# A change to a kernel

A Trainium2 kernel in Tile. Each change is traced through the code before it is run; then its result is given, and at the end why.

## The reference

~~~python
import jax, jax.numpy as jnp
from jax import lax
import numpy as np
D_MODEL = 1024
BATCH = 1
SEQ = 2048
DEPTH = 1
N_META = 16
BLOCK = 128
PAD = BLOCK - N_META
HEAD_DIM = 64
SB_HEADS = 8
SB_WIDTH = SB_HEADS * HEAD_DIM
SWA_Q_HEADS = 16
SWA_KV_HEADS = 2
SWA_GROUP = SWA_Q_HEADS // SWA_KV_HEADS
SWA_WIDTH = SWA_Q_HEADS * HEAD_DIM
SWA_KV_WIDTH = SWA_KV_HEADS * HEAD_DIM
WINDOW = 128
ROPE_THETA = 10000.0
RMS_EPS = 1e-6
SPLITS = (SB_WIDTH, SB_WIDTH, SB_WIDTH, SWA_WIDTH, SWA_KV_WIDTH, SWA_KV_WIDTH, SB_WIDTH, SWA_WIDTH, D_MODEL, D_MODEL)
IN_COLS = sum(SPLITS)
kernel_name = "hybrid_stickbreak_swa_sink_gated"
def rms_norm(x, g):
    xf = x.astype(jnp.float32)
    y = xf * lax.rsqrt(jnp.mean(xf * xf, axis=-1, keepdims=True) + RMS_EPS)
    return (y * g.astype(jnp.float32)).astype(x.dtype)
def rope(x, pos):
    half = HEAD_DIM // 2
    inv = ROPE_THETA ** (-jnp.arange(half, dtype=jnp.float32) / half)
    ang = pos.astype(jnp.float32)[:, None] * inv[None, :]
    cos = jnp.cos(ang)[None, :, None, :]
    sin = jnp.sin(ang)[None, :, None, :]
    x1 = x[..., :half].astype(jnp.float32)
    x2 = x[..., half:].astype(jnp.float32)
    out = jnp.concatenate([x1 * cos - x2 * sin, x2 * cos + x1 * sin], axis=-1)
    return out.astype(x.dtype)
def stick_breaking_attention(q, k, v, valid):
    B, L, H, d = q.shape
    scale = d ** -0.5
    outs = []
    for blk in range(L // BLOCK):
        q0 = blk * BLOCK
        end = q0 + BLOCK
        z = jnp.einsum('bqhd,bkhd->bhqk', q[:, q0:end], k[:, :end],
                       preferred_element_type=jnp.float32) * scale
        t = q0 + jnp.arange(BLOCK)
        s = jnp.arange(end)
        mask = (s[None, :] < t[:, None]) & valid[None, :end]
        log_beta = jax.nn.log_sigmoid(z)
        log_1m = jnp.where(mask, log_beta - z, 0.0)
        rev = lax.cumsum(log_1m, axis=3, reverse=True)
        suffix = jnp.concatenate([rev[..., 1:], jnp.zeros_like(rev[..., :1])], axis=-1)
        w = jnp.where(mask, jnp.exp(log_beta + suffix), 0.0)
        outs.append(jnp.einsum('bhqk,bkhd->bqhd', w.astype(v.dtype), v[:, :end]))
    return jnp.concatenate(outs, axis=1)
def sliding_window_sink_attention(q, k, v, sinks, valid):
    B, L, Hq, d = q.shape
    nb = L // BLOCK
    scale = d ** -0.5
    qb = q.reshape(B, nb, BLOCK, SWA_KV_HEADS, SWA_GROUP, d)
    def band(t):
        tb = t.reshape(B, nb, BLOCK, SWA_KV_HEADS, d)
        prev = jnp.pad(tb[:, :-1], ((0, 0), (1, 0), (0, 0), (0, 0), (0, 0)))
        return jnp.concatenate([prev, tb], axis=2)
    kb, vb = band(k), band(v)
    vblk = valid.reshape(nb, BLOCK)
    kvalid = jnp.concatenate([jnp.pad(vblk[:-1], ((1, 0), (0, 0)), constant_values=False), vblk], axis=1)
    scores = jnp.einsum('bnqhgd,bnkhd->bnhgqk', qb, kb,
                        preferred_element_type=jnp.float32) * scale
    diff = (BLOCK + jnp.arange(BLOCK))[:, None] - jnp.arange(2 * BLOCK)[None, :]
    mask = ((diff >= 0) & (diff < WINDOW))[None] & kvalid[:, None, :]
    scores = jnp.where(mask[None, :, None, None], scores, -jnp.inf)
    sink = sinks.astype(jnp.float32).reshape(SWA_KV_HEADS, SWA_GROUP)[None, None, :, :, None, None]
    sink = jnp.broadcast_to(sink, scores.shape[:-1] + (1,))
    probs = jax.nn.softmax(jnp.concatenate([scores, sink], axis=-1), axis=-1)[..., :-1]
    o = jnp.einsum('bnhgqk,bnkhd->bnqhgd', probs.astype(v.dtype), vb)
    return o.reshape(B, L, Hq * d)
def setup_inputs(seed: int = 0) -> dict:
    key = jax.random.key(seed)
    ks = jax.random.split(key, 10)
    f32 = jnp.float32
    x = jax.random.normal(ks[0], (BATCH, SEQ, D_MODEL), f32)
    meta_tokens = jax.random.normal(ks[1], (N_META, D_MODEL), f32)
    norm_gain = 1.0 + 0.02 * jax.random.normal(ks[2], (DEPTH, D_MODEL), f32)
    w_in = jax.random.normal(ks[3], (DEPTH, D_MODEL, IN_COLS), f32) * D_MODEL ** -0.5
    w_branch_sb = jax.random.normal(ks[4], (DEPTH, SB_WIDTH, D_MODEL), f32) * SB_WIDTH ** -0.5
    w_branch_swa = jax.random.normal(ks[5], (DEPTH, SWA_WIDTH, D_MODEL), f32) * SWA_WIDTH ** -0.5
    w_out = jax.random.normal(ks[6], (DEPTH, D_MODEL, D_MODEL), f32) * D_MODEL ** -0.5
    attn_sinks = jax.random.normal(ks[7], (DEPTH, SWA_Q_HEADS), f32)
    final_norm_gain = 1.0 + 0.02 * jax.random.normal(ks[8], (D_MODEL,), f32)
    return {"x": x, "meta_tokens": meta_tokens, "norm_gain": norm_gain, "w_in": w_in,
            "w_branch_sb": w_branch_sb, "w_branch_swa": w_branch_swa, "w_out": w_out,
            "attn_sinks": attn_sinks, "final_norm_gain": final_norm_gain}
def reference(x, meta_tokens, norm_gain, w_in, w_branch_sb, w_branch_swa, w_out, attn_sinks, final_norm_gain):
    B = x.shape[0]
    meta = jnp.broadcast_to(meta_tokens[None].astype(x.dtype), (B, N_META, D_MODEL))
    pad = jnp.zeros((B, PAD, D_MODEL), x.dtype)
    h = jnp.concatenate([pad, meta, x], axis=1)
    L = h.shape[1]
    idx = jnp.arange(L)
    valid = idx >= PAD
    pos = idx - PAD
    offsets = [int(o) for o in np.cumsum(SPLITS)[:-1]]
    for l in range(DEPTH):
        xn = rms_norm(h, norm_gain[l])
        proj = xn @ w_in[l]
        sb_q, sb_k, sb_v, sw_q, sw_k, sw_v, sb_z, sw_z, g_sb, g_sw = jnp.split(proj, offsets, axis=-1)
        o_sb = stick_breaking_attention(sb_q.reshape(B, L, SB_HEADS, HEAD_DIM),
                                        sb_k.reshape(B, L, SB_HEADS, HEAD_DIM),
                                        sb_v.reshape(B, L, SB_HEADS, HEAD_DIM), valid).reshape(B, L, SB_WIDTH)
        q = rope(sw_q.reshape(B, L, SWA_Q_HEADS, HEAD_DIM), pos)
        k = rope(sw_k.reshape(B, L, SWA_KV_HEADS, HEAD_DIM), pos)
        o_sw = sliding_window_sink_attention(q, k, sw_v.reshape(B, L, SWA_KV_HEADS, HEAD_DIM),
                                             attn_sinks[l], valid)
        y_sb = (o_sb * jax.nn.silu(sb_z)) @ w_branch_sb[l]
        y_sw = (o_sw * jax.nn.silu(sw_z)) @ w_branch_swa[l]
        merged = jax.nn.sigmoid(g_sb) * y_sb + jax.nn.sigmoid(g_sw) * y_sw
        h = h + merged @ w_out[l]
    return rms_norm(h, final_norm_gain)[:, BLOCK:]
_drawn_inputs = setup_inputs
def setup_inputs(seed=0):
    import zlib
    import numpy as np
    out = dict(_drawn_inputs(seed))
    spreads = {}
    factors = {'meta_tokens': 4.942, 'norm_gain': 8.0, 'attn_sinks': 8.0, 'final_norm_gain': 3.0}
    for name, (base, spread) in spreads.items():
        noise = np.random.default_rng([zlib.crc32(name.encode()), seed]).standard_normal(out[name].shape)
        drawn = base * np.exp(spread * noise) if base else spread * noise
        out[name] = __import__('jax').numpy.asarray(drawn.astype(out[name].dtype))
    for name, factor in factors.items():
        out[name] = (out[name] * factor).astype(out[name].dtype)
    return out
~~~

## The kernel

This version passes the check below. Parts that the changes do not touch are left out, as marked.

~~~python
from contextlib import ExitStack
import concourse.bass as bass
import concourse.tile as tile
from concourse import mybir
from concourse._compat import with_exitstack
F32 = mybir.dt.float32
F32R = mybir.dt.float32r
I32 = mybir.dt.int32
AF = mybir.ActivationFunctionType
ALU = mybir.AluOpType
AX = mybir.AxisListType
PSUM = bass.MemoryType.PSUM
DRAM = bass.MemoryType.DRAM
P = 128
D = 1024
KT = D // P
SEQ = 2048
NM = 16
GT = 512
RW = GT + NM
NB = SEQ // P
EPS = 1e-6
LT = 5
XS = 4
QB = 4
MID = 3
XP = (3, 7)
HS = True
SR = 1.05
ULAG = 3
AB = 6
QW = 6.0
C_SBQ, C_SBK, C_SBV, C_SWQ, C_SWK, C_SWV, C_SBZ, C_SWZ, C_GSB, C_GSW = (
    0, 512, 1024, 1536, 2560, 2688, 2816, 3328, 4352, 5376)
def f32(ap):
    return ap.bitcast(F32)
@with_exitstack
def tile_kernel(ctx, tc, x, xt, meta, metat, gain, w_in, w_sb, w_sw, w_out, sinks, fgain,
                cost, sint, ident_c, sel_c, out):
    nc = tc.nc
    V, A, G, T = nc.vector, nc.scalar, nc.gpsimd, nc.tensor
    def DMA(dst, src):
        nc.sync.dma_start(*(t.bitcast(F32) if t.dtype == F32R else t for t in (dst, src)))
    ctx.enter_context(tc.manual_schedule(engines={mybir.EngineType.PE}))
    cp = ctx.enter_context(tc.tile_pool(name="const", bufs=1, side="left"))
    dp = ctx.enter_context(tc.tile_pool(name="dram", bufs=1, space=DRAM))
    pp = ctx.enter_context(tc.tile_pool(name="ps", bufs=1, space=PSUM))
    def ps(tag):
        return pp.tile([P, 512], F32, tag=tag, name="ps_" + tag, bufs={"g": 2, "z": 2, "zm": 1, "t": 2, "o": 1}[tag])
    A.preload_act_table_set("natural_log_exp_and_others")
    ident = cp.tile([P, P], F32, name="ident")
    DMA(ident, ident_c)
    gn = cp.tile([P, KT], F32, name="gn")
    DMA(gn, gain.rearrange("o (k p) -> p (o k)", p=P))
    sel = cp.tile([P, 2, P], I32, name="sel")
    skb = cp.tile([P, 16], F32, name="skb")
    def late_consts():
        for i in range(2):
            DMA(sel[:, i, :], sel_c)
        DMA(skb, sinks.to_broadcast([P, 16]))
    vm = cp.tile([P, 4, 2, P], F32R, name="vm")
    wm = [cp.tile([P, GT], F32R, name=f"wm{i}") for i in range(2)]
    vn = cp.tile([P, 4], F32, name="vn")
    vf = cp.tile([P, 16], F32, name="vf")
    mx = cp.tile([P, KT, 48], F32R, name="mx")
    for t in (vm, mx):
        V.memset(f32(t), 0.0)
    def dram(name, shape, dt=F32):
        return dp.tile(shape, dt, tag=name, name=name)
    qd = [[dram(f"qd{p}_{g}", [2, P, GT], F32R) for g in range(4)] for p in range(4)]
    kd = [[dram(f"kd{p}_{g}", [2, P, GT + (NM if g == 3 else 0)], F32R) for g in range(4)] for p in range(4)]
    vd = [[dram(f"vd{p}_{g}", [2, P, 4, P], F32R) for g in range(4)] for p in range(4)]
    zs = [[dram(f"zs{p}_{g}", [P, GT]) for g in range(4)] for p in range(4)]
    zw = [[dram(f"zw{p}_{g}", [P, GT]) for g in range(4)] for p in range(8)]
    gs = [[dram(f"gs{p}_{g}", [P, GT]) for g in range(4)] for p in range(8)]
    gw = [[dram(f"gw{p}_{g}", [P, GT]) for g in range(4)] for p in range(8)]
    od = [[dram(f"od{p}_{g}", [P, GT]) for g in range(4)] for p in range(4)]
    ow = [[dram(f"ow{p}_{g}", [P, GT]) for g in range(4)] for p in range(8)]
    ksv = dram("ksv", [P, 4, P], F32R)
    vsv = dram("vsv", [P, 2 * P], F32R)
    vsplit, hsplit = [False], [True]
    def split(h, l, src):
        if hsplit[0]:
            A.copy(h, src)
        else:
            G.tensor_scalar(h, src, 1.0, 1.0, op0=ALU.mult, op1=ALU.mult)
        (V if vsplit[0] else G).tensor_tensor(l, src, f32(h), op=ALU.subtract)
    def evac_split(h, l, acc, scale=1.0):
        A.activation(h, acc, AF.Copy, scale=scale)
        V.scalar_tensor_tensor(l, acc, scale, f32(h), op0=ALU.mult, op1=ALU.subtract)
    def rsqrt(r, ssq, pool, mid=lambda: None):
        V.tensor_scalar(ssq, ssq, 1.0 / D, EPS, op0=ALU.mult, op1=ALU.add)
        A.activation(r, ssq, AF.Ln)
        A.activation(r, r, AF.Exp, scale=-0.5)
        mid()
        t = pool.tile([P, 4], F32, tag="nwt", name="nwt", bufs=2)[:r.shape[0], :r.shape[1]]
        V.tensor_tensor(t, r, r, op=ALU.mult)
        V.tensor_tensor(t, t, ssq, op=ALU.mult)
        V.tensor_scalar(t, t, -0.5, 1.5, op0=ALU.mult, op1=ALU.add)
        V.tensor_tensor(r, r, t, op=ALU.mult)
    clock = [0.0]
    def weave(main, side, ratio, credit=0.0):
        for c in main:
            clock[0] += c
            credit = min(credit + c * ratio, 6.0)
            while credit > 0:
                n = next(side, None)
                if n is None:
                    credit = float("-inf")
                    break
                if n == 0:
                    credit = 0.0
                    break
                credit -= n
        return credit
    def chain(*gens):
        for g in gens:
            yield from g
    def drain(*gens):
        for _ in chain(*gens):
            pass
    wp = ctx.enter_context(tc.tile_pool(name="w", bufs=1, side="right"))
    kept = {}
    put_off, ready = [], {}
    def load(c0, w=w_in):
        raw = wp.tile([P, KT, P], F32, tag="raw", name="raw", bufs=2)[:, :w.shape[2], :]
        DMA(raw, w[c0 // P])
        return raw
    def weights(c0, w=w_in, raw=None):
# ... lines 130 to 132 left out
        wh, wl = (wp.tile([P, KT, P], F32R, tag=t, name=t, bufs=3)[:, :n, :] for t in ("wh", "wl"))
        key = w.name, c0
        if key in kept:
            for t, k in zip((wh, wl), kept.pop(key)):
                DMA(t, k)
            return wh, wl
        raw = load(c0, w) if raw is None else raw
        split(wh, wl, raw)
        kept[key] = [dram(f"{t}_{w.name}_{c0}", [P, n, P], F32R) for t in "hl"]
        for t, k in zip((wh, wl), kept[key]):
            if put_off is None:
                DMA(k, t)
            else:
                put_off.append((k, t))
        return wh, wl
    cst = ExitStack()
    def rings():
        lp = cst.enter_context(tc.tile_pool(name="cl", bufs=1, side="left"))
        return lambda dt=F32R: lp.tile([P, GT], dt, tag="L", name="ringl", bufs=32)
    def gated(src, zz, k, g, ring, stg):
        a, b = stg(), stg()
        DMA(a, src[k][g])
        DMA(b, zz[k][g])
        V.tensor_tensor(a, a, b, op=ALU.mult)
        h, l = ring(), ring()
        A.copy(h, a)
        V.tensor_tensor(l, a, f32(h), op=ALU.subtract)
        return h, l
    def finish(ringl, osw, first):
        cp = cst.enter_context(tc.tile_pool(name="wb", bufs=1, side="right"))
        banks = iter(range(1 << 30))
        def bank():
            return ps("gzt"[next(banks) % 3])
        def ringr(dt=F32R):
            return cp.tile([P, GT], dt, tag="R", name="ringr", bufs=32)
        def small(tag, bufs):
            return cp.tile([P, GT], F32, tag=tag, name=tag, bufs=bufs)
        fg = cp.tile([P, D], F32, name="fg")
        DMA(fg, fgain.to_broadcast([P, D]))
        def project(acc, ws, ox):
            nk = len(ox)
            for k in range(nk):
                (wh, wl), (h, l) = ws, ox[k]
                T.matmul(acc, lhsT=wh[:, k, :], rhs=h, start=k == 0, stop=False)
                T.matmul(acc, lhsT=wh[:, k, :], rhs=l, start=False, stop=False)
                T.matmul(acc, lhsT=wl[:, k, :], rhs=h, start=False, stop=k == nk - 1)
        for half, groups in enumerate(halves):
            part, merged, wo = {}, {}, {}
            def out_weights(k, ch):
                raw = small("a", AB)
                DMA(raw, w_out[0, k * P:(k + 1) * P, ch * GT:(ch + 1) * GT])
                h, l = wo[k, ch] = ringr(), ringr()
                A.copy(h, raw)
                V.tensor_tensor(l, raw, f32(h), op=ALU.subtract)
# ... lines 187 to 189 left out
            for d, g in order:
                if d == 4 and g == groups[0]:
                    osb = {(k, g): gated(od, zs, k, g, ringr, lambda: small("a", AB)) for g in groups for k in range(4)}
                if d not in ws_of:
                    ws_of[d] = first if half == d == 0 else weights(d * P, w_sw)
                ws = ws_of[d]
                acc = bank()
                project(acc, ws, [osw[k, g] for k in range(8)])
                gt = small("gt", 3)
# ... lines 199 to 201 left out
            for d in range(8):
                ws = weights(d * P, w_sb)
                for g in groups:
                    acc = bank()
                    project(acc, ws, [osb[k, g] for k in range(4)])
                    gt = small("gt", 3)
# ... lines 208 to 214 left out
            for g in groups:
                for t0 in range(0, 4, 2):
                    res, ssq = {}, {}
                    end = (half, g, t0) == (1, groups[1], 2)
                    for ch in range(2):
                        cs = slice(ch * GT, (ch + 1) * GT)
                        for t in (t0, t0 + 1):
                            row = g * GT + t * P
                            if ch == 0:
                                res[t] = cp.tile([P, D], F32, tag="xr", name="res", bufs=3)
                                DMA(res[t], x[row:row + P, :])
                            acc = bank()
                            ts = slice(t * P, (t + 1) * P)
                            for k in range(KT):
# ... lines 229 to 234 left out
                            sq = cp.tile([P, GT], mybir.dt.bfloat16, tag="a", name="sq", bufs=AB)
                            if ch == 0:
                                ssq[t] = cp.tile([P, 2], F32, tag="ssq", name="ssq2", bufs=4)
                            A.activation(sq, r, AF.Square, accum_out=ssq[t][:, ch:ch + 1])
                            if end and t == 3:
                                V.tensor_tensor(r, r, fg[:, cs], op=ALU.mult)
                                if ch == 0:
                                    s0 = cp.tile([P, 1], F32, tag="rs", name="rs2", bufs=4)
# ... lines 243 to 246 left out
                    for t in (t0, t0 + 1):
                        row = g * GT + t * P
                        if end and t == 3:
                            s1 = ssq[t][:, 1:2]
                            rs, u = (cp.tile([P, 1], F32, tag="rs", name="rs2", bufs=4) for _ in range(2))
# ... lines 252 to 264 left out
                        rs = cp.tile([P, 1], F32, tag="rs", name="rs2", bufs=4)
# ... lines 266 to 273 left out
            osw = osw2
    fst = ExitStack()
    xp = fst.enter_context(tc.tile_pool(name="x", bufs=1, side="right"))
    tp = fst.enter_context(tc.tile_pool(name="tmp", bufs=1, side="right"))
    xh, xl = {}, {}
    def tmp(dt=F32, rows=P):
        return tp.tile([rows, GT], dt, tag="tmp", name="tmp", bufs=7)
    def ring_x(dt=F32):
        return tp.tile([P, GT], dt, tag="xs", name="xs", bufs=XS)
    def sums():
        return tp.tile([P, 2, 4], F32, tag="ssq", name="ssq", bufs=3)
    def squares(src, rows, n):
        ssq = sums()
        for i in range(n):
            for f in range(2):
                t = ring_x()
                DMA(t[:rows], src[i * rows:(i + 1) * rows, f * GT:(f + 1) * GT])
                A.activation(t[:rows], t[:rows], AF.Square, accum_out=ssq[:rows, f, i:i + 1])
        return ssq
    def scales(ssq, rows, n, tag="rs", mid=lambda: None):
        V.tensor_tensor(ssq[:rows, 0, :n], ssq[:rows, 0, :n], ssq[:rows, 1, :n], op=ALU.add)
        rs = tp.tile([P, 4], F32, tag=tag, name="rs", bufs=2)
        rsqrt(rs[:rows, :n], ssq[:rows, 0, :n], tp, mid)
        return rs
    def spread(rs, rows, n):
        acc = ps("t")
        for i in range(n):
            T.transpose(acc[:, i * rows:(i + 1) * rows], rs[:rows, i:i + 1].to_broadcast([rows, P]), ident[:rows, :rows])
        return acc[:, :n * rows]
    def group_scales(g, tag="rs"):
        return scales(squares(x[g * GT:(g + 1) * GT, :], P, 4), P, 4, tag)
    def scale_rows(rs, rb=None):
        if rb is None:
            rb = tp.tile([P, GT], F32, tag="rb", name="rb", bufs=1)
        A.copy(rb, spread(rs, P, 4))
        return rb
    def x_tiles(key, n):
        xh[key] = xp.tile([P, KT, GT], F32R, tag=f"xh{n}", name="xh")
        xl[key] = xp.tile([P, KT, GT], F32R, tag=f"xl{n}", name="xl")
    def normal(g, k, t, rb):
        V.scalar_tensor_tensor(t, t, gn[:, k:k + 1], rb, op0=ALU.mult, op1=ALU.mult)
        A.copy(xh[g][:, k, :], t)
        yield
        V.tensor_tensor(xl[g][:, k, :], t, f32(xh[g][:, k, :]), op=ALU.subtract)
    def prep(g, rs):
        x_tiles(g, g % 2)
        rb = scale_rows(rs)
        for k in range(KT):
            t = ring_x()
            DMA(t, xt[g, k])
            drain(normal(g, k, t, rb))
    def prep_meta(rs):
        t = ring_x()[:, :KT * NM].rearrange("p (k t) -> p k t", k=KT)
        DMA(t, metat.rearrange("(k p) t -> p k t", p=P))
        rows = spread(rs, NM, 1)
        V.tensor_tensor(t, t, gn.unsqueeze(2).to_broadcast([P, KT, NM]), op=ALU.mult)
        V.tensor_tensor(t, t, rows.unsqueeze(1).to_broadcast([P, KT, NM]), op=ALU.mult)
        yield
        A.copy(mx[:, :, 0:NM], t)
        V.tensor_tensor(mx[:, :, 32:], t, f32(mx[:, :, 0:NM]), op=ALU.subtract)
    def gemm(acc, w, g, pm=None):
        wh, wl = w
        for k in range(KT):
            T.matmul(acc, lhsT=wh[:, k, :], rhs=xh[g][:, k, :], start=k == 0, stop=False)
            T.matmul(acc, lhsT=wh[:, k, :], rhs=xl[g][:, k, :], start=False, stop=False)
            T.matmul(acc, lhsT=wl[:, k, :], rhs=xh[g][:, k, :], start=False, stop=k == KT - 1)
            if k < KT - 1 or pm is not None:
                yield 0.65
        if pm is not None:
            gemm_meta(pm, w)
    def gemm_meta(pm, w):
        for k in range(KT):
            for t in w:
                T.matmul(pm[:48, :P], lhsT=mx[:, k, :], rhs=t[:, k, :], start=k == 0 and t is w[0],
                         stop=k == KT - 1 and t is w[1])
    def meta_sum(pm):
        t = tp.tile([NM, P], F32, tag="ms", name="ms", bufs=2)
        A.copy(t, pm[32:48, :P])
        V.tensor_tensor(t, pm[0:NM, :P], t, op=ALU.add)
        return t
    def meta_cols(ms, bank="zm"):
        tr = ps(bank)
        T.transpose(tr[:, :NM], ms, ident[:NM, :NM])
        return tr[:, :NM]
    def col_tile(w, g, use, first=False, bank="g", mbank="zm"):
        acc = ps(bank)
        pm = ps(mbank) if first else None
        yield from gemm(acc, w, g, pm)
        use(g, acc, None if pm is None else meta_sum(pm))
        yield 0.65
    def sb_k(p):
        def use(g, acc, ms):
            h, l = tmp(F32R), tmp(F32R)
            evac_split(h, l, acc)
            for i, t in enumerate((h, l)):
                DMA(kd[p][g][i][:, :GT], t)
            if ms is not None:
                def later():
                    mc = meta_cols(ms, "t" if p < 2 else "zm")
                    h, l = tmp(F32R)[:, :NM], tmp(F32R)[:, :NM]
                    A.copy(h, mc)
                    V.tensor_tensor(l, mc, f32(h), op=ALU.subtract)
                    for i, t in enumerate((h, l)):
                        DMA(kd[p][3][i][:, GT:], t)
                pending.append(later)
        return weights(C_SBK + p * P), use, True
    def sb_q(p):
        def use(g, acc, ms):
            h, l = tmp(F32R), tmp(F32R)
            evac_split(h, l, acc, 0.125)
            DMA(qd[p][g][0], h)
            DMA(qd[p][g][1], l)
        return weights(C_SBQ + p * P), use, False
    def to_rows(acc, hv, lv):
        t = tmp()
        A.copy(t, acc)
        def later():
            tr = ps("zm")
            for i in range(4):
                T.transpose(tr[:, i * P:(i + 1) * P], t[:, i * P:(i + 1) * P], ident)
            evac_split(hv, lv, tr.rearrange("p (b a d) -> p b a d", b=4, a=2))
        return later
    def meta_rows(ms, hv, lv):
        mv = ms.rearrange("p (a d) -> p a d", a=2)
        A.copy(hv, mv)
        V.tensor_tensor(lv, mv, f32(hv), op=ALU.subtract)
    pending, soon, late = [], [], []
    def flush(queue):
        todo = queue[:]
        del queue[:]
        for f in todo:
            f()
    def flush_all():
        while soon or late or pending:
            for queue in (soon, late, pending):
                flush(queue)
    def sb_v(p):
        def use(g, acc, ms):
            t, d = tmp(), tmp()
            A.copy(t, acc)
            V.tensor_tensor(d[:, :GT - 1], t[:, 1:], acc[:, :GT - 1], op=ALU.subtract)
            f0 = p % 2 * 8
            A.copy(vf[:, f0 + g % 2 * 4:f0 + g % 2 * 4 + 4], t.rearrange("p (b q) -> p b q", b=4)[:, :, 0])
            def join(nxt):
                V.tensor_tensor(d[:, GT - 1:], nxt, t[:, GT - 1:], op=ALU.subtract)
                if g % 2 == 0:
                    A.copy(vn[:, p:p + 1], t[:, 0:1])
            def rows():
                tr = ps("zm")
                for i in range(4):
                    T.transpose(tr[:, i * P:(i + 1) * P], d[:, i * P:(i + 1) * P], ident)
                vt = tp.tile([P, 4, 2, P], F32R, tag="vt", name="vt", bufs=1)
                evac_split(vt[:, :, :, 0:64], vt[:, :, :, 64:128], tr.rearrange("p (b a d) -> p b a d", b=4, a=2))
                DMA(vd[p][g].rearrange("a p b d -> p b a d"), vt)
            def firsts():
                tr = ps("zm")
                T.transpose(tr[:8, :P], vf[:, f0:f0 + 8], ident)
                vb = tmp(F32R)[:8, :2 * P].rearrange("p (a d) -> p a d", a=2)
                meta_rows(tr[:8, :P], vb[:, :, 0:64], vb[:, :, 64:128])
                DMA(vm[64 + 4 * g:72 + 4 * g, p], vb)
            def meta():
                mc = meta_cols(ms)
                m = tmp()
                mv, md = m[:, :NM + 1], m[:, 32:32 + NM]
                G.memset(mv[:, NM:], 0.0)
                A.copy(mv[:, :NM], mc)
                V.tensor_tensor(md, mv[:, 1:], mv[:, :NM], op=ALU.subtract)
                join(mv[:, 0:1])
                def turned():
                    tr = ps("t")
                    T.transpose(tr[:NM, :P], md, ident)
                    meta_rows(tr[:NM, :P], vm[0:NM, p, :, 0:64], vm[0:NM, p, :, 64:128])
                    A.copy(vm[32:32 + NM, p], f32(vm[0:NM, p]))
                    rows()
                soon.append(turned)
            if ms is None:
                join(vn[:, p:p + 1] if g % 2 else vf[:, f0 + 4:f0 + 5])
            pending.append(rows if ms is None else meta)
            if g % 2 == 0:
                pending.append(lambda: late.append(firsts))
        return weights(C_SBV + p * P), use, "back"
    def gate(c0, dst, silu):
        def use(g, acc, ms):
            e = tmp()
            A.activation(e, acc, AF.Sigmoid)
            if silu:
                V.tensor_tensor(e, acc, e, op=ALU.mult)
            DMA(dst[g], e)
        return weights(c0), use, False
    def tiles_by_tile(makes, groups, meta=False):
        for mk in makes:
            w, use, wants = mk()
            for n, g in enumerate(reversed(groups) if wants == "back" else groups):
                yield from lagged(col_tile(w, g, use, meta and wants and n == 0))
    def by_group(ts, groups):
        for g in groups:
            for w, use, _ in ts:
                yield from lagged(col_tile(w, g, use))
    def lagged(gen):
        for n, c in enumerate(gen):
            yield c
            if n in (2, 4, 6):
                flush({2: soon, 4: late, 6: pending}[n])
    def window(half, groups, sp):
        kk = sp.tile([P, 4, 9 * P], F32R, name="kk")
        vv = sp.tile([P, 9, 2, P], F32R, name="vv")
        ct = sp.tile([P, 2 * GT], F32, name="ct")
        sn = sp.tile([P, 2 * GT], F32, name="sn")
        DMA(ct, cost[:, groups[0] * GT:(groups[0] + 2) * GT])
        DMA(sn, sint[:, groups[0] * GT:(groups[0] + 2) * GT])
        if half == 0:
            cm = sp.tile([P, NM], F32, name="cm")
            sm = sp.tile([P, NM], F32, name="sm")
# ... lines 487 to 489 left out
            G.memset(f32(vv[:, 8]), 0.0)
        else:
            DMA(kk[:, :, 8 * P:], ksv)
            DMA(vv[:, 8].rearrange("p a d -> p (a d)"), vsv)
        def rope(acc, c, s, t, u, scale):
            for o in range(0, P, 64):
                A.activation(u[o:o + 32], acc[o + 32:o + 64], AF.Copy, scale=scale)
                A.activation(u[o + 32:o + 64], acc[o:o + 32], AF.Copy, scale=scale)
            V.scalar_tensor_tensor(t, acc, scale, c, op0=ALU.mult, op1=ALU.mult)
            V.tensor_tensor(u, u, s, op=ALU.mult)
            G.tensor_tensor(t, t, u, op=ALU.add)
        def put_k(t, c0, n):
            cs = slice(c0, c0 + n)
            for a in range(2):
                r = slice(64 * a, 64 * a + 64)
                o = slice(64 - 64 * a, 128 - 64 * a)
                for d in (r, o):
                    A.copy(kk[d, 2 * a, cs], t[r])
                for d in (r, o):
                    V.tensor_tensor(kk[d, 2 * a + 1, cs], t[r], f32(kk[r, 2 * a, cs]), op=ALU.subtract)
        def cols(n):
            return slice(n * GT, (n + 1) * GT)
        def sw_k():
            def use(g, acc, ms):
                n = g - groups[0]
                t = tmp()
                rope(acc, ct[:, cols(n)], sn[:, cols(n)], t, tmp(), 1.0)
                put_k(t, n * GT, GT)
                if ms is not None:
                    def later():
                        t, u = (tmp()[:, :NM] for _ in range(2))
                        rope(meta_cols(ms), cm, sm, t, u, 1.0)
                        put_k(t, 8 * P, NM)
                    pending.append(later)
            return weights(C_SWK), use, True
        def sw_v():
            def use(g, acc, ms):
                n = g - groups[0]
                rows = to_rows(acc, vv[:, 4 * n:4 * n + 4, :, 0:64], vv[:, 4 * n:4 * n + 4, :, 64:128])
                def later():
                    rows()
                    if ms is not None:
                        meta_rows(ms, vv[:NM, 8, :, 0:64], vv[:NM, 8, :, 64:128])
                    if half == 0 and n == 0:
                        DMA(ksv, kk[:, :, 0:P])
                        DMA(vsv, vv[:, 0].rearrange("p a d -> p (a d)"))
                pending.append(later)
            return weights(C_SWV), use, True
        qs = {}
        def sw_q(p):
            def use(g, acc, ms):
                n = g - groups[0]
                t = tmp()
                rope(acc, ct[:, cols(n)], sn[:, cols(n)], t, tmp(), 0.125)
                q = sp.tile([P, 2, GT], F32R, tag="q", name="q", bufs=QB)
                for a in range(2):
                    r = slice(64 * a, 64 * a + 64)
                    o = slice(64 - 64 * a, 128 - 64 * a)
                    A.copy(q[r, a, :], t[r])
                    V.tensor_tensor(q[o, a, :], t[r], f32(q[r, a, :]), op=ALU.subtract)
                qs[p, g] = q, clock[0] + QW
            return weights(C_SWQ + p * P), use, False
        def scores(s, g, i, st):
            kv = s // 2
            blk = 4 * (g - groups[0]) + i
            sc = sp.tile([P, 4, P + 1], F32, tag="sc", name="sc", bufs=4)
# ... lines 556 to 559 left out
            for pr in range(2):
                acc = ps("z")
                av = acc.rearrange("p (a c k) -> p a c k", a=2, c=2)
                for a in range(2):
                    lq = qs[2 * s + pr, g][0][:, a, i * P:(i + 1) * P]
                    for hl in range(2):
                        T.matmul(acc[:, a * 256:(a + 1) * 256], lhsT=lq,
                                 rhs=kk[:, 2 * kv + hl, blk * P:(blk + 2) * P], start=hl == 0, stop=hl == 1)
                nk = NM if edge else P
                A.copy(sc[:, 2 * pr:2 * pr + 2, :nk], av[:, :, 1, :nk])
                V.copy_predicated(sc[:, 2 * pr:2 * pr + 2, :P], sel, av[:, :, 0, :])
            nm, den = (sp.tile([P, 4], F32, tag=t, name=t, bufs=2) for t in ("nm", "den"))
# ... lines 572 to 578 left out
        def differences(b):
            w = tmp().rearrange("p (b a d) -> p b a d", b=2, a=2)
            V.tensor_tensor(w, f32(vv[:, b:b + 2]), f32(vv[:, b + 1:b + 3]), op=ALU.subtract)
            t = tmp()[:, :2 * P].rearrange("p (b a d) -> p b a d", b=2, a=2)
            V.tensor_tensor(t, w[:, :, :, 0:64], w[:, :, :, 64:], op=ALU.add)
            d = ring_x(F32R).rearrange("p (b a d) -> p b a d", b=2, a=2)
            A.copy(d[:, :, :, 0:64], t)
            V.tensor_tensor(d[:, :, :, 64:], t, f32(d[:, :, :, 0:64]), op=ALU.subtract)
            dv.extend([d[:, 0], d[:, 1]])
        def turn(s, g, i, st):
            tr = ps("t")
            for hh in range(4):
                T.transpose(tr[:, hh * P:(hh + 1) * P], st["sc"][:, hh, :P], ident)
            ph, pl, ch, cl = (sp.tile([P, 4, P], F32R, tag=t, name=t, bufs=1) for t in ("ph", "pl", "ch", "cl"))
            evac_split(ph, pl, tr.rearrange("p (a k) -> p a k", a=4))
            for full, cur in ((ph, ch), (pl, cl)):
                G.affine_select(out=cur, in_=f32(full), pattern=[[0, 4], [-1, P]],
                                compare_op=ALU.is_ge, fill=0.0, base=0, channel_multiplier=1)
            st["p"] = (ph, pl, ch, cl)
        def values(s, g, i, st):
            kv = s // 2
            blk = 4 * (g - groups[0]) + i
            if i == 0:
                os_[0] = sp.tile([P, 2, GT], F32, tag="os", name="os", bufs=1)
# ... lines 603 to 637 left out
    def stick(groups, bp):
# ... lines 639 to 646 left out
        def load_kv(h, g):
            p, a = divmod(h, 2)
            r = slice(64 * a, 64 * a + 64)
            if h not in kt:
                kt[h] = bp.tile([P, (4 - groups[0]) * GT + NM], F32R, tag="k", name="kt", bufs=2)
            for c in range(g, 4):
                if (h, c) in vc:
                    continue
                c0 = (c - groups[0]) * GT
                cs = slice(c0, c0 + GT + (NM if c == 3 else 0))
                DMA(kt[h][0:64, cs], kd[p][c][0][r])
                DMA(kt[h][64:128, cs], kd[p][c][1][r])
                v = vc[h, c] = bp.tile([P, 4, P], F32R, tag="v", name="vc", bufs=5)
                DMA(v, vd[p][c][a])
        def load_q(h, g):
            p, a = divmod(h, 2)
            r = slice(64 * a, 64 * a + 64)
            q1 = bp.tile([P, GT], F32R, tag="q1", name="q1", bufs=2)
            q2 = bp.tile([P, GT], F32R, tag="q2", name="q2", bufs=2)
            for t in range(2):
                DMA(q1[64 * t:64 * t + 64], qd[p][g][t][r])
                DMA(q2[64 * t:64 * t + 64], qd[p][g][1 - t][r])
            return q1, q2
        state = {}
        def row(h, g, n, j):
# ... lines 672 to 678 left out
            end = b0 + nb == NB
            w = nb * P + (NM if end and nb < 4 else 0)
            k0 = (b0 - 4 * groups[0]) * P
            own = end and nb == 4
            z = ps("z")
            zm = ps("zm") if own else None
            for t, qt in enumerate(st["q"]):
                lq = qt[:, j * P:(j + 1) * P]
                T.matmul(z[:, :w], lhsT=lq, rhs=kt[h][:, k0:k0 + w], start=t == 0, stop=t == 1)
                if own:
                    T.matmul(zm[:, :NM], lhsT=lq, rhs=kt[h][:, k0 + w:k0 + w + NM], start=t == 0, stop=t == 1)
            r = bp.tile([P, RW], F32, tag="row", name="row", bufs=12)
            A.activation(r[:, :w], z[:, :w], AF.Sigmoid, scale=-1.0)
            if own:
                A.activation(r[:, w:w + NM], zm[:, :NM], AF.Sigmoid, scale=-1.0)
                w += NM
            if n == 0:
                G.affine_select(out=r[:, :P], in_=r[:, :P], pattern=[[1, P]], compare_op=ALU.is_ge,
                                fill=1.0, base=-1, channel_multiplier=-1)
            V.tensor_tensor_scan(r[:, :w], r[:, :w], r[:, :w], last[j] if n else 1.0, op0=ALU.mult, op1=ALU.min)
            last[j] = r[:, w - 1:w]
            rows_of[h, g, n, j] = r
        def turn(h, g, n, i):
            i = 3 - i if n == 0 else i
            nr = i + 1 if n == 0 else 4
            tr = ps("t")
            for j in range(nr):
                k0 = (i - j) % 4 * P
                T.transpose(tr[:, j * P:(j + 1) * P], rows_of[h, g, n - (j > i), j][:, k0:k0 + P], ident)
            m = nr * P
            wh = bp.tile([P, GT], F32R, tag="wh", name="wth", bufs=3)
            wl = bp.tile([P, GT], F32R, tag="wl", name="wtl", bufs=3)
            evac_split(wh[:, :m], wl[:, :m], tr[:, :m])
            av_todo.append((h, g, vc[h, g + n][:, i, :], wh[:, :m], wl[:, :m], n == 0 and i == 3, i == (0 if g == 3 else 3) and g + n == 3))
        def turn_meta(h, g):
            p, a = divmod(h, 2)
            tr = ps("zm")
            for j in range(4):
                T.transpose(tr[:NM, j * P:(j + 1) * P], rows_of[h, g, 3 - g, j][:, GT - P * j:GT - P * j + NM], ident)
            w = wm[g % 2]
            evac_split(w[0:NM], w[32:32 + NM], tr[:NM])
            av_todo.append((h, g, vm[:, p, a, :], w, None, False, False))
        def values():
            h, g, v, wh, wl, first, last = av_todo.pop(0)
            st = state[h, g]
            if first:
                st["o"] = ps("o")
            o = st["o"]
            n = wh.shape[1]
            for r in (wh, wl):
                if r is not None:
                    T.matmul(o[:, :n], lhsT=v, rhs=r, start=first and r is wh, stop=last and r is wl)
            if last:
                p, a = divmod(h, 2)
                t = tmp(rows=64)
                A.copy(t, o[64:128])
                V.tensor_tensor(t, o[0:64], t, op=ALU.add)
                DMA(od[p][g][64 * a:64 * a + 64], t)
            return 0.22 if wl is None else 0.43
        steps = [(h, g, n, j) for h in range(8) for g in reversed(groups) for n in range(4 - g) for j in range(4)]
        n = len(steps)
        turned = []
        for s in range(n + LT + 3):
            if s < n:
                row(*steps[s])
                yield 0.45
            t = s - LT
            if 0 <= t < n:
                if sum(steps[t][1:3]) == steps[t][3] == 3:
                    turn_meta(*steps[t][:2])
                    turned.append(s)
                    yield 0.43
                turn(*steps[t])
                turned.append(s)
                yield 0.43
            while av_todo and turned[0] < s - 1:
                del turned[0]
                yield values()
    sbt = [lambda p=p, f=f: f(p) for f, p in ((sb_k, 0), (sb_k, 1), (sb_q, 0), (sb_v, 0), (sb_v, 1), (sb_q, 1),
                                              (sb_k, 2), (sb_v, 2), (sb_q, 2), (sb_k, 3), (sb_v, 3), (sb_q, 3))]
    gts = ([lambda p=p: gate(C_SBZ + p * P, zs[p], True) for p in range(4)]
           + [lambda p=p: gate(C_SWZ + p * P, zw[p], True) for p in range(8)]
           + [lambda p=p: gate(C_GSB + p * P, gs[p], False) for p in range(8)]
           + [lambda p=p: gate(C_GSW + p * P, gw[p], False) for p in range(8)])
    halves = ([2, 3], [0, 1])
    g0, g1 = halves[0]
    with (tc.tile_pool(name="start", bufs=1, side="left") as bp,
          tc.manual_schedule(engines={mybir.EngineType.DVE, mybir.EngineType.Activation, mybir.EngineType.SP})):
        hsplit[0] = vsplit[0] = True
        raws, accs, ms = [], {}, [None] * 3
        def unscaled(g, k, t):
            DMA(t, xt[g, k])
            uh, ul = xh["u", g][:, k, :], xl["u", g][:, k, :]
            A.activation(uh, t, AF.Copy, scale=gn[:, k:k + 1])
            V.scalar_tensor_tensor(ul, t, gn[:, k:k + 1], f32(uh), op0=ALU.mult, op1=ALU.subtract)
        def wide(g, i):
            t = bp.tile([P, D], F32, tag="row0", name="row0", bufs=3)
            DMA(t, x[g * GT + i * P:g * GT + (i + 1) * P, :])
            return t
        def square(t, ssq, i, f=0):
            A.activation(t, t, AF.Square, accum_out=ssq[:, f, i:i + 1])
        def products(g, n, tag):
            accs[g, n] = ps(tag)
            drain(gemm(accs[g, n], ts[n][0], ("u", g)))
        def meta_product(n):
            pm = ps("zm")
            gemm_meta(pm, ts[n][0])
            ms[n] = meta_sum(pm)
        def scaled(g, n, rb):
            t = tmp()
            V.tensor_tensor(t, accs[g, n], rb, op=ALU.mult)
            return t
        def in_turns(*gens):
            live = list(gens)
            while live:
                live = [i for i in live if next(i, i) is not i]
        ssq0, ssq1 = sums(), sums()
        for t in (ssq0, ssq1):
            V.memset(t, 0.0)
        ts = [sbt[0]()]
        x_tiles(("u", g0), 1)
        for k in range(KT):
            raws.append(bp.tile([P, GT], F32, tag="raw0", name="raw0", bufs=KT))
            unscaled(g0, k, raws[k])
        ts.append(sbt[2]())
        ssm = squares(meta, NM, 1)
        ts.append(sbt[1]())
        products(g0, 0, "g")
        products(g0, 1, "g")
        metas = prep_meta(scales(ssm, NM, 1))
        next(metas)
        def blocks(g):
            r = slice(g * GT + 3 * P, (g + 1) * GT)
            ts = [(wide(g, i), i, 0) for i in range(3)] + [(ring_x(), 3, f) for f in range(2)]
            for t, i, f in ts[3:]:
                DMA(t, x[r, f * GT:(f + 1) * GT])
            return ts
        for t, i, f in blocks(g0):
            square(t, ssq0, i, f)
        drain(metas)
        rs = scales(ssq0, P, 4)
        products(g0, 2, "z")
        xh["u", g1] = bp.tile([P, KT, GT], F32R, tag="uh", name="uh")
        xl["u", g1] = bp.tile([P, KT, GT], F32R, tag="ul", name="ul")
        for k in range(KT):
            unscaled(g1, k, bp.tile([P, GT], F32, tag="raw1", name="raw1", bufs=4) if k < 4 else tmp())
        rb0 = scale_rows(rs, bp.tile([P, GT], F32, tag="rb0", name="rb0"))
        products(g1, 0, "z")
        x_tiles(g0, 0)
        todo = blocks(g1)
        raw2 = [load(c) for c in (C_SWK, C_SWV)]
        for k, t in put_off:
            DMA(k, t)
        del put_off[:]
        x_tiles(g1, 1)
        new = []
        outs = {}
        def last_weights(n):
            c = (C_SWK, C_SWV)[n]
            ready[c] = weights(c, raw=raw2[n])
        for k in range(0, KT, 2):
            if k == 4:
                outs[g0, 0] = scaled(g0, 0, rb0)
            if k == 6:
                hsplit[0] = False
                outs[g0, 1] = scaled(g0, 1, rb0)
                rs = scales(ssq1, P, 4, mid=lambda: last_weights(0))
            in_turns(*(normal(g0, j, raws[j], rb0) for j in (k, k + 1)))
            if k == 2:
                meta_product(0)
            for t, i, f in todo[:2]:
                square(t, ssq1, i, f)
            del todo[:2]
        last_weights(1)
        products(g1, 1, "o")
        meta_product(2)
        products(g1, 2, "t")
        rb1 = scale_rows(rs)
        vsplit[0] = False
        for k in range(4):
            new.append(ring_x())
            DMA(new[k], xt[g1, k])
        raw = load(C_SWQ)
        pair = wp.tile([P, KT, P], F32, tag="raw", name="raw", bufs=2).rearrange("p k c -> p (k c)")
        for k in (4, 5):
            new.append(pair[:, (k - 4) * GT:(k - 3) * GT])
            DMA(new[k], xt[g1, k])
        for k, t in put_off:
            DMA(k, t)
        del put_off[:]
        ready[C_SWQ] = weights(C_SWQ, raw=raw)
        outs[g0, 2] = scaled(g0, 2, rb0)
        for n in range(3):
            ts[n][1](g0, outs[g0, n], ms[n])
        for n in range(3):
            outs[g1, n] = scaled(g1, n, rb1)
        for k, t in put_off:
            DMA(k, t)
        for k in range(0, KT, 2):
            in_turns(*(normal(g1, j, new[j], rb1) for j in (k, k + 1)))
            if k == 0:
                for j in (6, 7):
                    new.append(ring_x())
                    DMA(new[j], xt[g1, j])
    put_off = None
    held = pending[:]
    del pending[:]
    for half, groups in enumerate(halves):
        with tc.tile_pool(name=f"swa{half}", bufs=1, side="left") as sp:
            m = half == 0
            vsplit[0] = True
            if not m:
                ts = [mk() for mk in sbt[:3]]
                rs = rs1
            if not m:
                prep(groups[1], rs)
                drain(by_group(ts, groups[:1]), by_group(ts, groups[1:]))
            if m:
                late_consts()
            sw_k, sw_v, sw_q, attend, ending = window(half, groups, sp)
            q = [[lambda p=p: sw_q(p) for p in (2 * s, 2 * s + 1)] for s in range(4)]
            steps = [(s, g) for s in range(4) for g in groups]
            if m:
                (wk, use_k, _), (wv, use_v, _), (wq, use_q, _) = sw_k(), sw_v(), sw_q(0)
                drain(col_tile(wk, g0, use_k), col_tile(wv, g0, use_v))
                held[:], pending[:] = pending[:], held[:]
                drain(lagged(col_tile(wq, g0, use_q, bank="z")))
                pending.extend(held)
                for n in range(3):
                    ts[n][1](g1, outs[g1, n], None)
                drain(lagged(col_tile(wk, g1, use_k, True, "o", "t")))
                soon.extend(pending)
                del pending[:]
                drain(col_tile(wv, g1, use_v, True, "z", "t"))
                vsplit[0] = False
                drain(tiles_by_tile(q[0][1:], groups[:1]))
                vsplit[0] = True
            else:
                drain(tiles_by_tile([sw_k, sw_v], groups), tiles_by_tile(q[0], groups[:1]))
            drain(tiles_by_tile(sbt[3:4], groups, m))
            main = chain(*[chain(tiles_by_tile(q[s], [g]), tiles_by_tile(sbt[3 + j:4 + j], groups, m))
                           for j, (s, g) in enumerate(steps) if j], tiles_by_tile([sbt[11], *gts[:3]], groups, m))
            side = attend()
            weave(main, side, 4 * 2.15 / 20.8 * SR)
            ending.append(1)
            drain(side)
            flush_all()
        with tc.tile_pool(name=f"sb{half}", bufs=1, side="left") as bp:
            vsplit[0] = False
            side = stick(groups, bp)
            drain(tiles_by_tile(gts[3:4], groups))
            rest = 25 if half == 0 else 23
            cost_sb = 8 * sum(4 * (4 - g) for g in groups) * 1.31 + 16 * 0.75
            ratio = cost_sb / ((rest - 4) * 10.4)
            left = weave(tiles_by_tile(gts[4:14], groups), side, ratio)
            if half == 0:
                rs0, rs1 = (group_scales(g) for g in halves[1])
            weave(tiles_by_tile(gts[14:rest], groups), side, ratio, left)
            drain(side)
        if half == 0:
            ts = [mk() for mk in gts[rest:]]
            drain(by_group(ts, groups[:1]), by_group(ts[:1], groups[1:]))
            prep(halves[1][0], rs0)
            drain(by_group(ts[1:], groups[1:]))
        else:
            ringl = rings()
            osw = {}
            todo = [(k, g) for g in halves[0] for k in range(8)]
            for mk in gts[rest:]:
                if mk is gts[-1]:
                    with tc.manual_schedule(engines={mybir.EngineType.Activation}):
                        drain(tiles_by_tile([mk], groups))
                        A.preload_act_table_set("natural_log_exp_and_others")
                else:
                    drain(tiles_by_tile([mk], groups))
                for k, g in todo[:4]:
                    osw[k, g] = gated(ow, zw, k, g, ringl, tmp)
                del todo[:4]
            for k, g in todo:
                osw[k, g] = gated(ow, zw, k, g, ringl, tmp)
    first = weights(0, w_sw)
    fst.close()
    finish(ringl, osw, first)
    cst.close()
_OUT = (2048, 1024)
def kernel(**inputs):
# ... lines 965 to 974 left out
    def col_tiles(w):
        return w.reshape(w.shape[0] // P, P, w.shape[1] // P, P).transpose(2, 1, 0, 3)
    arrays = {
# ... lines 978 to 988 left out
        "cost": np.tile(np.cos(ang).astype(np.float32), (4, 1)),
        "sint": np.tile(np.concatenate([-sin, sin]), (2, 1)),
# ... lines 991 to 995 left out
    args = [nc.dram_tensor(f"in_{k}", v.shape, mybir.dt.from_np(v.dtype), kind="ExternalInput").ap()
            for k, v in arrays.items()]
    args.append(nc.dram_tensor("out_0", _OUT, F32, kind="ExternalOutput").ap())
# ... lines 999 to 1003 left out
~~~

## The check

Each version is built for the chip and then run in the instruction-level simulator with its race detector on. The run must end, and the outputs must be finite and agree with the reference within bounds. A version can fail by a data race, a semaphore race, a deadlock, NaN or inf, wrong values, a read of memory that it has not written, or a refusal by the build. The simulator fills memory that was never written with NaN and refuses most reads of bytes that still belong to an earlier tile. Tile gives a tile its slot at its first write; tiles of one tag take their slots in the order in which the code first writes them, while other ready work may be reordered; a deadlock over slots is found when the kernel is built.

## Change 1, to the kernel above

~~~diff
--- before.py
+++ after.py
@@ -77,6 +77,7 @@
     od = [[dram(f"od{p}_{g}", [P, GT]) for g in range(4)] for p in range(4)]
     ow = [[dram(f"ow{p}_{g}", [P, GT]) for g in range(4)] for p in range(8)]
     ksv = dram("ksv", [P, 4, P], F32R)
+    msd = [dram(f"msd{p}", [NM, P]) for p in range(2)]
     vsv = dram("vsv", [P, 2 * P], F32R)
     vsplit, hsplit = [False], [True]
     def split(h, l, src):
@@ -369,7 +370,10 @@
                 DMA(kd[p][g][i][:, :GT], t)
             if ms is not None:
                 def later():
-                    mc = meta_cols(ms, "t" if p < 2 else "zm")
+                    if p < 2:
+                        t = tp.tile([NM, P], F32, tag="ms", name="ms", bufs=2)
+                        DMA(t, msd[p])
+                    mc = meta_cols(t if p < 2 else ms, "t" if p < 2 else "zm")
                     h, l = tmp(F32R)[:, :NM], tmp(F32R)[:, :NM]
                     A.copy(h, mc)
                     V.tensor_tensor(l, mc, f32(h), op=ALU.subtract)
@@ -762,8 +766,10 @@
            + [lambda p=p: gate(C_GSW + p * P, gw[p], False) for p in range(8)])
     halves = ([2, 3], [0, 1])
     g0, g1 = halves[0]
+    hand = ExitStack()
+    hand.enter_context(tc.manual_schedule(engines={mybir.EngineType.DVE}))
     with (tc.tile_pool(name="start", bufs=1, side="left") as bp,
-          tc.manual_schedule(engines={mybir.EngineType.DVE, mybir.EngineType.Activation, mybir.EngineType.SP})):
+          tc.manual_schedule(engines={mybir.EngineType.Activation, mybir.EngineType.SP})):
         hsplit[0] = vsplit[0] = True
         raws, accs, ms = [], {}, [None] * 3
         def unscaled(g, k, t):
@@ -784,6 +790,7 @@
             pm = ps("zm")
             gemm_meta(pm, ts[n][0])
             ms[n] = meta_sum(pm)
+            DMA(msd[n // 2], ms[n])
         def scaled(g, n, rb):
             t = tmp()
             V.tensor_tensor(t, accs[g, n], rb, op=ALU.mult)
@@ -900,19 +907,19 @@
             steps = [(s, g) for s in range(4) for g in groups]
             if m:
                 (wk, use_k, _), (wv, use_v, _), (wq, use_q, _) = sw_k(), sw_v(), sw_q(0)
-                drain(col_tile(wk, g0, use_k), col_tile(wv, g0, use_v))
-                held[:], pending[:] = pending[:], held[:]
-                drain(lagged(col_tile(wq, g0, use_q, bank="z")))
-                pending.extend(held)
+                drain(col_tile(wk, g0, use_k), col_tile(wv, g0, use_v), col_tile(wq, g0, use_q, bank="z"))
                 for n in range(3):
                     ts[n][1](g1, outs[g1, n], None)
                 drain(lagged(col_tile(wk, g1, use_k, True, "o", "t")))
-                soon.extend(pending)
+                meta_k = pending[:]
                 del pending[:]
                 drain(col_tile(wv, g1, use_v, True, "z", "t"))
+                hand.close()
                 vsplit[0] = False
                 drain(tiles_by_tile(q[0][1:], groups[:1]))
                 vsplit[0] = True
+                late.extend(meta_k)
+                pending.extend(held)
             else:
                 drain(tiles_by_tile([sw_k, sw_v], groups), tiles_by_tile(q[0], groups[:1]))
             drain(tiles_by_tile(sbt[3:4], groups, m))
~~~

### Trace

1. Hunks in order.
- Hunk 1: two fp32 DRAM tiles `msd0`, `msd1`, each [16, 128].
- Hunk 2: `later` in `sb_k`, for p < 2, takes a new tile of tag "ms" (2 slots), loads `msd[p]` into it, and transposes that instead of `ms`.
- Hunk 3: DVE leaves the inner `manual_schedule` and gets its own in the stack `hand`, entered before it.
- Hunk 4: `meta_product(n)` also issues `DMA(msd[n // 2], ms[n])`.
- Hunk 5: `col_tile(wq, g0, ...)` is no longer lagged; the swap of `held` and `pending` goes; the meta half of `sw_k` is kept in `meta_k`; `hand.close()` follows the `wv` tile of g1; `late` and `pending` are filled just before `sbt[3:4]`.

2. Does index `n // 2` match p? `ts` is built from `sbt[0]`, `sbt[2]`, `sbt[1]`, that is `sb_k(0)`, `sb_q(0)`, `sb_k(1)`. `meta_product(0)` fills `msd[0]` and `meta_product(2)` fills `msd[1]`. The reader uses p = 0 and p = 1. Both shapes are [NM, P] in fp32, so nothing is cast. The index is right.

3. Are the names in `later` bound? `t` is local to it, because the loop `for i, t in enumerate((h, l))` already assigns it. For p of 2 or 3 the expression `t if p < 2 else ms` never evaluates `t`. `ms` is still tested by `if ms is not None`, and `ts[n][1](g0, outs[g0, n], ms[n])` still passes a tile for n = 0 and 2. In the second half `by_group` gives no meta product, so `ms` is None there and no stale `msd` is loaded. No name is unbound.

4. Is the DRAM round trip ordered? The writer is a DMA from `ms[n]`, which `V.tensor_tensor(t, pm[0:NM, :P], t, op=ALU.add)` fills before it. The reader loads the same DRAM tile through the same helper. The Trainium skill's DMA page says two DMAs on one queue are not ordered and the later must wait on the first one's semaphore. `msd` is a pool tile, like the copies in `kept`, so Tile records write-then-read and emits that wait. The bytes are written in the start block and read in the first tile of `sbt[3]`.

5. Tag "ms", 2 slots, in order of first write:
- #1 is `ms[0]` and #2 is `ms[2]`; each one's last access is now its DMA in the start block.
- #3 is the `sw_k` meta sum (tile `wk`, g1) and #4 the `sw_v` one (tile `wv`, g1).
- #5 and #6 are the two reloads; #7 is the meta sum of `sb_v(0)`.

#3 and #4 need #1 and #2 free, which their DMAs provide. #4 is last read in the `sw_v` `later`, flushed from `pending` at n = 6 of the `sw_q(1)` tile. #3 is last read by the transpose in `rope(meta_cols(ms), ...)`, now in `late`, flushed at n = 4 of the first `sb_v(0)` tile. #5 and #6 come at n = 6 of that tile, when both slots are free in code order. #7 comes after its gemm, and by then the PE transposes of #5 and #6 stand earlier in PE order. There is no cycle on this tag.

6. The queues by hand. After the start block `held` = [K0, K1].
- The three unlagged tiles leave `pending` = [V0], from `use_v` at g0.
- `lagged(col_tile(wk, g1, ...))` flushes V0 at n = 6, then `use_k` appends the meta K step, moved into `meta_k`.
- `wv` at g1 appends V1. The `sw_q(1)` tile flushes V1 at n = 6.
- Then `late` = [meta K], `pending` = [K0, K1]. `tiles_by_tile(sbt[3:4], groups, m)` starts with g = 3 and `first` true, and flushes both.

Every step runs once, before `attend()` is advanced and before `stick`. So the meta columns of `kk` and of `kd[p][3]` are written ahead of their readers. The bodies of `attend` and `load_kv` are partly left out; the printed `scores` reads `kk` only within `attend`.

7. PSUM. In the first `sb_v(0)` tile `pm = ps("zm")` is called before the meta K step asks for `ps("zm")`, and "zm" has one buffer. Could the two lock? A slot goes to a tile at its first write. `pm` is first written in `gemm_meta`, after the eighth k step, while the meta K transpose is written at n = 4. Transpose, `rope` reads, then `pm`: the order is consistent. K0 and K1 use "t" with two buffers and each is read at once. The unlagged `wq` uses "z", where nothing else is held. V0 takes "zm" alone.

8. Tag "tmp", 7 slots. `outs[g1, 0..2]` hold 3 entering the block. The `wk` rope adds 2, making 5. `use_v` holds 1 (4), and the `wq` rope adds 2, making 6. `ts[n][1](g1, ...)` adds h and l: 3 + 1 + 2 = 6 at most, then falls. The wait for V0 is over at n = 6 of `wk` g1. At the `sb_v(0)` tile the deferred steps take pairs that are freed by their DMA or by `put_k`. The peak is 6 of 7.

9. Can DVE in code order lock against ACT and SP, which are now free to reorder in this stretch? Tiles of one tag are first written in code order, and steps 5, 7 and 8 show code order always finds a slot. So the earliest unfinished instruction has its inputs done and its slot available; PE and DVE both follow that same order. In `rope`, DVE waits on ACT writes that stand before it. No wait on a later DVE instruction appears.

10. The nesting of schedules: PE outermost, `hand` inside, the ACT and SP context inside that. The inner one exits first, `hand` second; last in, first out. The tile pools "start" and "swa0" open and close within `hand`'s span or around its end, as they do within PE's span. How the builder treats the crossing with a pool is not printed, and no fault follows from it.

11. SP in the start block is in code order, and the new DMA waits for the meta sum. That sum depends on `mx` and on weights, whose DMAs stand earlier, and on DVE and ACT steps written before it. It stalls SP briefly and closes no loop.

12. Weighing: no step reached a failure. The riskiest new access is the reload of `msd[p]` into a "ms" slot while #3 and #4 are live. It is closed by the flush order, `late` at n = 4 before `pending` at n = 6, and by the Tile dependency on the DRAM tile. The arithmetic is unchanged, since an fp32 copy goes out and back. The forecast is that the version will pass, with small doubt left for the builder's handling of `hand`.

Verdict before the run: it passes the check (chance of passing: 88 in 100).

### Result

The version passed the check.

## Why change 1 passed

A near version produced NaN or inf:

~~~text
NonfiniteError: kd0_3_99 has 1024 nan elements, 3.0303030303030303%
~~~

From that version to this one:

~~~diff
--- before.py
+++ after.py
@@ -767,6 +767,8 @@
     halves = ([2, 3], [0, 1])
     g0, g1 = halves[0]
+    hand = ExitStack()
+    hand.enter_context(tc.manual_schedule(engines={mybir.EngineType.DVE}))
     with (tc.tile_pool(name="start", bufs=1, side="left") as bp,
-          tc.manual_schedule(engines={mybir.EngineType.DVE, mybir.EngineType.Activation, mybir.EngineType.SP})):
+          tc.manual_schedule(engines={mybir.EngineType.Activation, mybir.EngineType.SP})):
         hsplit[0] = vsplit[0] = True
         raws, accs, ms = [], {}, [None] * 3
@@ -889,6 +891,4 @@
     held = pending[:]
     del pending[:]
-    hand = ExitStack()
-    hand.enter_context(tc.manual_schedule(engines={mybir.EngineType.DVE}))
     for half, groups in enumerate(halves):
         with tc.tile_pool(name=f"swa{half}", bufs=1, side="left") as sp:
@@ -919,4 +919,6 @@
                 drain(tiles_by_tile(q[0][1:], groups[:1]))
                 vsplit[0] = True
+                late.extend(meta_k)
+                pending.extend(held)
             else:
                 drain(tiles_by_tile([sw_k, sw_v], groups), tiles_by_tile(q[0], groups[:1]))
~~~

The restored hand-offs carry the risk. After the start block, `held = pending[:]` takes the two `sb_k` meta steps (p = 0, 1) off the queue, and `meta_k = pending[:]` later takes the `sw_k` one. `late.extend(meta_k)` and `pending.extend(held)` put them back before `drain(tiles_by_tile(sbt[3:4], groups, m))`, whose first `lagged` tile flushes `late` at n = 4 and `pending` at n = 6.

The near version lacks both lines, so those closures never run and `DMA(kd[p][3][i][:, GT:], t)` never executes for p = 0 and 1. The message fits exactly: `kd0_3` rows are 512 + 16 = 528 wide, and a 64-row read holds 64 × 528 = 33792 elements, of which 64 × 16 = 1024 are unwritten, 3.0303%. That is the shape of `load_kv`'s `DMA(kt[h][0:64, cs], kd[p][c][0][r])` at c = 3. The rule, from the check and the message: memory that was never written is filled with NaN, and this read of the DRAM tile `kd0_3` met it.

Moving `hand` ahead of the start block does not bear on those bytes. What the lost `sw_k` step does to `kk` is not told by that message, and the lines near its set-up are left out.

On a chip. No chip run of this version is shown, and a pass in the simulator leaves that open.

The trace in hindsight. The forecast was right. Step 6 decided it: it followed the three deferred steps through `held`, `meta_k`, `late` and `pending` and placed the writes of `kd[p][3]` ahead of their readers, exactly what the near version loses. One aside in step 6 is false: `load_kv` is not partly left out but printed whole; what is left out is in `attend` and at the head of `stick`. The verdict does not hang on it.

Recounts agree: "ms" tiles #1 to #7 in step 5, the `tmp` peak 3 + 1 + 2 = 6 of 7 in step 8, flush at n = 4 and 6.

Step 9's general claim about slots rests only on the tags of steps 5, 7 and 8 ("ms", "zm", "t", "z" and "tmp"), and step 10 leaves the builder's treatment of `hand` closing inside a pool open. The pass settles both for the build and simulator. Step 6 rests partly on the left-out body of `attend`; the `kd` loads in `load_kv` are printed.

To carry over. When a change moves deferred closures out of a queue into side lists, trace each list back to a flush that runs before the first read of the bytes its closures write.
